# Retimed per-head scan schedule, and the gated-delta output projection started under the last two heads' scans

A Trainium2 kernel in Tile, reviewed for correctness before it was run.

## The reference

~~~python
import math
import jax, jax.numpy as jnp
from jax import lax
import numpy as np
D_MODEL = 1024
BATCH = 1
SEQ = 512
DEPTH = 2
DEC_BATCH = 1
DEC_SEQ = 256
PAST_LEN = 128
N_MIXERS = 2
N_FOURIER_LAYERS = (DEPTH + 1) // 2
N_GDN_LAYERS = DEPTH // 2
FNET_GROUP_DIM = 128
FNET_GROUPS = D_MODEL // FNET_GROUP_DIM
GDN_HEAD_DIM = 128
GDN_HEADS = D_MODEL // GDN_HEAD_DIM
GDN_QK_DIM = GDN_HEADS * GDN_HEAD_DIM
GDN_V_DIM = GDN_HEADS * GDN_HEAD_DIM
GDN_QKV_DIM = 2 * GDN_QK_DIM + GDN_V_DIM
GDN_PROJ_DIM = GDN_QKV_DIM + GDN_V_DIM + 4 * GDN_HEADS
CONV_K = 5
CHUNK = 64
FFN_DIM = ((8 * D_MODEL + 3 * 256 - 1) // (3 * 256)) * 256
EPS = 1e-6
kernel_name = 'hybrid_fnet_gdn_adaln_encoder'
def rmsnorm(x, g):
    xf = x.astype(jnp.float32)
    y = xf * lax.rsqrt(jnp.mean(xf * xf, axis=-1, keepdims=True) + EPS)
    return (y * g.astype(jnp.float32)).astype(x.dtype)
def l2norm(t):
    return t * lax.rsqrt(jnp.sum(t * t, axis=-1, keepdims=True) + EPS)
def fourier_mixer(h, w, b):
    bsz, s, d = h.shape
    hf = h.astype(jnp.float32).reshape(bsz, s, FNET_GROUPS, FNET_GROUP_DIM)
    mixed = jnp.fft.fft2(hf, axes=(1, 3), norm='ortho').real.reshape(bsz, s, d).astype(h.dtype)
    return mixed @ w + b
def centred_depthwise_conv(x, w):
    ch = x.shape[-1]
    return lax.conv_general_dilated(
        x, w[:, None, :].astype(x.dtype), window_strides=(1,),
        padding=[(CONV_K // 2, CONV_K // 2)],
        dimension_numbers=('NWC', 'WIO', 'NWC'), feature_group_count=ch)
def gated_delta_chunked(q, k, v, g, beta):
    bsz, s, nh, dk = q.shape
    dv = v.shape[-1]
    n = s // CHUNK
    def chunkify(t):
        return t.reshape(bsz, n, CHUNK, nh, -1).transpose(0, 3, 1, 2, 4)
    q, k, v = chunkify(q), chunkify(k), chunkify(v)
    g = g.reshape(bsz, n, CHUNK, nh).transpose(0, 3, 1, 2)
    beta = beta.reshape(bsz, n, CHUNK, nh).transpose(0, 3, 1, 2)
    gc = jnp.cumsum(g, axis=-1)
    tril = jnp.tril(jnp.ones((CHUNK, CHUNK), dtype=bool))
    strict = jnp.tril(jnp.ones((CHUNK, CHUNK), dtype=bool), -1)
    diff = gc[..., :, None] - gc[..., None, :]
    decay_mat = jnp.exp(jnp.where(tril, diff, -jnp.inf))
    kb = k * beta[..., None]
    a_mat = jnp.where(strict, jnp.einsum('bhnid,bhnjd->bhnij', kb, k) * decay_mat, 0.0)
    ia = a_mat + jnp.eye(CHUNK, dtype=jnp.float32)
    rhs = jnp.concatenate([v * beta[..., None], kb * jnp.exp(gc)[..., None]], axis=-1)
    sol = lax.linalg.triangular_solve(ia, rhs, left_side=True, lower=True, unit_diagonal=True)
    u, w = sol[..., :dv], sol[..., dv:]
    qk = jnp.einsum('bhnid,bhnjd->bhnij', q, k) * decay_mat
    q_dec = q * jnp.exp(gc)[..., None]
    k_dec = k * jnp.exp(gc[..., -1:] - gc)[..., None]
    g_last = jnp.exp(gc[..., -1])
    def step(state, xs):
        qk_i, qd_i, kd_i, u_i, w_i, gl_i = xs
        delta = u_i - jnp.einsum('bhcd,bhdv->bhcv', w_i, state)
        o = jnp.einsum('bhcd,bhdv->bhcv', qd_i, state) + jnp.einsum('bhij,bhjv->bhiv', qk_i, delta)
        state = state * gl_i[..., None, None] + jnp.einsum('bhcd,bhcv->bhdv', kd_i, delta)
        return state, o
    xs = tuple(jnp.moveaxis(t, 2, 0) for t in (qk, q_dec, k_dec, u, w, g_last))
    s0 = jnp.zeros((bsz, nh, dk, dv), jnp.float32)
    _, o = lax.scan(step, s0, xs)
    return o.transpose(1, 0, 3, 2, 4).reshape(bsz, s, nh, dv)
def gdn_mixer(h, w_in, conv_w, a_log, dt_bias, norm_g, w_out):
    bsz, s, _ = h.shape
    proj = h @ w_in
    qkv = jax.nn.silu(centred_depthwise_conv(proj[..., :GDN_QKV_DIM], conv_w))
    z = proj[..., GDN_QKV_DIM:GDN_QKV_DIM + GDN_V_DIM].astype(jnp.float32).reshape(bsz, s, GDN_HEADS, GDN_HEAD_DIM)
    ab = proj[..., GDN_QKV_DIM + GDN_V_DIM:].astype(jnp.float32).reshape(bsz, s, 4, GDN_HEADS)
    qkv = qkv.astype(jnp.float32)
    q = qkv[..., :GDN_QK_DIM].reshape(bsz, s, GDN_HEADS, GDN_HEAD_DIM)
    k = qkv[..., GDN_QK_DIM:2 * GDN_QK_DIM].reshape(bsz, s, GDN_HEADS, GDN_HEAD_DIM)
    v = qkv[..., 2 * GDN_QK_DIM:].reshape(bsz, s, GDN_HEADS, GDN_HEAD_DIM)
    q = l2norm(q) * (GDN_HEAD_DIM ** -0.5)
    k = l2norm(k)
    g = -jnp.exp(a_log.astype(jnp.float32)) * jax.nn.softplus(ab[:, :, 0:2] + dt_bias.astype(jnp.float32))
    beta = jax.nn.sigmoid(ab[:, :, 2:4])
    o_fwd = gated_delta_chunked(q, k, v, g[:, :, 0], beta[:, :, 0])
    o_bwd = gated_delta_chunked(q[:, ::-1], k[:, ::-1], v[:, ::-1], g[:, ::-1, 1], beta[:, ::-1, 1])[:, ::-1]
    o = o_fwd + o_bwd
    o = o * lax.rsqrt(jnp.mean(o * o, axis=-1, keepdims=True) + EPS) * norm_g.astype(jnp.float32) * jax.nn.silu(z)
    return o.reshape(bsz, s, GDN_V_DIM).astype(h.dtype) @ w_out
def swiglu(h, w_gu, w_down):
    gu = h @ w_gu
    return (jax.nn.silu(gu[..., :FFN_DIM]) * gu[..., FFN_DIM:]) @ w_down
def trunk(x, c, ada_w, ada_b, norm_mix_g, norm_ffn_g, fnet_w, fnet_b, gdn_w_in, gdn_conv_w,
          gdn_a_log, gdn_dt_bias, gdn_norm_g, gdn_w_out, ffn_w_gu, ffn_w_down,
          final_ada_w, final_ada_b, final_norm_g):
    cs = jax.nn.silu(c)
    for layer in range(DEPTH):
        mod = (cs @ ada_w[layer] + ada_b[layer])[:, None, :]
        sh1, sc1, g1, sh2, sc2, g2 = jnp.split(mod, 6, axis=-1)
        h = rmsnorm(x, norm_mix_g[layer]) * (1.0 + sc1) + sh1
        idx = layer // N_MIXERS
        if layer % N_MIXERS == 0:
            y = fourier_mixer(h, fnet_w[idx], fnet_b[idx])
        else:
            y = gdn_mixer(h, gdn_w_in[idx], gdn_conv_w[idx], gdn_a_log[idx], gdn_dt_bias[idx],
                          gdn_norm_g[idx], gdn_w_out[idx])
        x = x + g1 * y
        h = rmsnorm(x, norm_ffn_g[layer]) * (1.0 + sc2) + sh2
        x = x + g2 * swiglu(h, ffn_w_gu[layer], ffn_w_down[layer])
    fmod = (cs @ final_ada_w + final_ada_b)[:, None, :]
    sh, sc = jnp.split(fmod, 2, axis=-1)
    return rmsnorm(x, final_norm_g) * (1.0 + sc) + sh
def setup_inputs(seed: int = 0) -> dict:
    key = jax.random.key(seed)
    ks = jax.random.split(key, 24)
    D = D_MODEL
    def nrm(k, shape, scale):
        return jax.random.normal(k, shape, jnp.float32) * scale
    dt = jnp.exp(jax.random.uniform(ks[13], (N_GDN_LAYERS, 2, GDN_HEADS), jnp.float32,
                                    minval=math.log(1e-3), maxval=math.log(1e-1)))
    return {
        'x_prompt': nrm(ks[0], (BATCH, SEQ, D), 1.0),
        'x_sample': nrm(ks[1], (DEC_BATCH, DEC_SEQ, D), 1.0),
        'c_prompt': nrm(ks[2], (BATCH, D), 1.0),
        'c_sample': nrm(ks[3], (DEC_BATCH, D), 1.0),
        'ada_w': nrm(ks[4], (DEPTH, D, 6 * D), 0.5 * D ** -0.5),
        'ada_b': nrm(ks[5], (DEPTH, 6 * D), 0.02),
        'norm_mix_g': 1.0 + nrm(ks[6], (DEPTH, D), 0.02),
        'norm_ffn_g': 1.0 + nrm(ks[7], (DEPTH, D), 0.02),
        'fnet_w': nrm(ks[8], (N_FOURIER_LAYERS, D, D), D ** -0.5),
        'fnet_b': nrm(ks[9], (N_FOURIER_LAYERS, D), 0.02),
        'gdn_w_in': nrm(ks[10], (N_GDN_LAYERS, D, GDN_PROJ_DIM), D ** -0.5),
        'gdn_conv_w': nrm(ks[11], (N_GDN_LAYERS, CONV_K, GDN_QKV_DIM), CONV_K ** -0.5),
        'gdn_a_log': jnp.log(jax.random.uniform(ks[12], (N_GDN_LAYERS, 2, GDN_HEADS), jnp.float32,
                                                minval=1.0, maxval=16.0)),
        'gdn_dt_bias': dt + jnp.log(-jnp.expm1(-dt)),
        'gdn_norm_g': 1.0 + nrm(ks[14], (N_GDN_LAYERS, GDN_HEAD_DIM), 0.02),
        'gdn_w_out': nrm(ks[15], (N_GDN_LAYERS, GDN_V_DIM, D), GDN_V_DIM ** -0.5),
        'ffn_w_gu': nrm(ks[16], (DEPTH, D, 2 * FFN_DIM), D ** -0.5),
        'ffn_w_down': nrm(ks[17], (DEPTH, FFN_DIM, D), FFN_DIM ** -0.5),
        'final_ada_w': nrm(ks[18], (D, 2 * D), 0.5 * D ** -0.5),
        'final_ada_b': nrm(ks[19], (2 * D,), 0.02),
        'final_norm_g': 1.0 + nrm(ks[20], (D,), 0.02),
    }
def reference(x_prompt, x_sample, c_prompt, c_sample, ada_w, ada_b, norm_mix_g, norm_ffn_g,
              fnet_w, fnet_b, gdn_w_in, gdn_conv_w, gdn_a_log, gdn_dt_bias, gdn_norm_g, gdn_w_out,
              ffn_w_gu, ffn_w_down, final_ada_w, final_ada_b, final_norm_g):
    y_prompt = trunk(x_prompt, c_prompt, ada_w, ada_b, norm_mix_g, norm_ffn_g, fnet_w, fnet_b,
                     gdn_w_in, gdn_conv_w, gdn_a_log, gdn_dt_bias, gdn_norm_g, gdn_w_out,
                     ffn_w_gu, ffn_w_down, final_ada_w, final_ada_b, final_norm_g)
    y_sample = trunk(x_sample, c_sample, ada_w, ada_b, norm_mix_g, norm_ffn_g, fnet_w, fnet_b,
                     gdn_w_in, gdn_conv_w, gdn_a_log, gdn_dt_bias, gdn_norm_g, gdn_w_out,
                     ffn_w_gu, ffn_w_down, final_ada_w, final_ada_b, final_norm_g)
    return (y_prompt, y_sample)
_drawn_inputs = setup_inputs
def setup_inputs(seed=0):
    import zlib
    import numpy as np
    out = dict(_drawn_inputs(seed))
    spreads = {}
    factors = {'norm_mix_g': 7.861,
     'norm_ffn_g': 7.021,
     'fnet_b': 8.0,
     'gdn_norm_g': 25.971,
     'final_norm_g': 9.345,
     'final_ada_b': 2.966}
    for name, (base, spread) in spreads.items():
        noise = np.random.default_rng([zlib.crc32(name.encode()), seed]).standard_normal(out[name].shape)
        drawn = base * np.exp(spread * noise) if base else spread * noise
        out[name] = __import__('jax').numpy.asarray(drawn.astype(out[name].dtype))
    for name, factor in factors.items():
        out[name] = (out[name] * factor).astype(out[name].dtype)
    return out
~~~

## The kernel before

This version passed the check below.

Parts that the change does not touch are left out, as marked.

~~~python
import heapq
import math
from contextlib import ExitStack
from functools import partial
import numpy as np
import concourse.bass as bass
import concourse.tile as tile
from concourse import mybir
from concourse._compat import with_exitstack
F32 = mybir.dt.float32
F32R = mybir.dt.float32r
AF = mybir.ActivationFunctionType
ALU = mybir.AluOpType
AX = mybir.AxisListType
PSUM = bass.MemoryType.PSUM
DRAM = bass.MemoryType.DRAM
P = 128
D = 1024
KC = D // P
S0, S1 = 512, 256
T = S0 + S1
NT = T // P
SEGS = ((0, S0), (S0, S1))
FFN = 2816
HC = FFN // P
H = 8
EPS = 1e-6
PARTS = (((0, 4), (4, 4), (8, 4), (12, 4), (16, 4), (20, 2)), ((0, 2), (2, 4), (6, 4), (10, 4), (14, 4), (18, 4)))
HT = T // 2
HK = KC // 2
NEV0, NEV1 = S0 // 4 + 1, S1 // 4 + 1
BASE = 16
WS = 2
XC = (0, 0, 0, 0, 0, 0)
R2G = (3,)
GROUPS = ((S0, T), (0, 2 * P), (2 * P, S0))
YW = 512
PAIRS = (1, 3, 5)
ST = 4
SGB = 3
M7 = 2
WP = 5
LEVELS = (16, 32, 64)
UN = (P + 1) * P
LANES = NT * P // BASE
LSTEP = BASE * (P + 1)
NEGBIG = -1e30
HOPS = (1150.0, 1300.0, 1500.0, 1400.0, 1300.0, 2080.0, 1150.0, 2700.0)
PLACES = (16100.0, 20200.0, 22900.0, 29400.0, 36200.0)
SCAN = 34100.0
_TAB = {}
def _tables():
    cols = {}
    parts = []
    def add(name, a):
        cols[name] = (sum(p.shape[1] for p in parts), a.shape[1])
        parts.append(a.astype(np.float32))
    i = np.arange(P)
    ph = 2 * np.pi * ((i[:, None] * i[None, :]) % P) / P
# ... lines 60 to 88 left out
COLS = _TAB["cols"]
FCOLS = _TAB["fcols"]
GCOLS = _TAB["n"] - FCOLS
@with_exitstack
def encoder_kernel(
    ctx, tc, x_prompt, x_sample, c_prompt, c_sample, ada_w, ada_b, norm_mix_g, norm_ffn_g, fnet_w, fnet_b,
    gdn_w_in, gdn_conv_w, gdn_a_log, gdn_dt_bias, gdn_norm_g, gdn_w_out, ffn_w_gu, ffn_w_down,
    final_ada_w, final_ada_b, final_norm_g, ident_d, tab_d, y_prompt, y_sample,
):
    nc = tc.nc
    V, A_, G = nc.vector, nc.scalar, nc.gpsimd
    const = ctx.enter_context(tc.tile_pool(name="const", reuse_waits="tile", bufs=1))
    hpool = ctx.enter_context(tc.tile_pool(name="hpool", reuse_waits="tile", bufs=1))
    dram = ctx.enter_context(tc.tile_pool(name="dram", reuse_waits="tile", bufs=1, space=DRAM))
    ident = const.tile([P, P], F32, name="ident")
    nc.sync.dma_start(ident, ident_d)
    ones = const.tile([P, P], F32, name="ones")
    V.memset(ones, 1.0)
    eps = const.tile([P, 1], F32, name="eps")
    V.memset(eps, EPS)
    epsq = const.tile([P, 1], F32, name="epsq")
    V.memset(epsq, P * EPS * EPS)
    def mm(out, lhsT, rhs, start=True, stop=True, **kw):
        return nc.tensor.matmul(out, lhsT, rhs, start=start, stop=stop, **kw)
    def ln_exp_tables(after):
# ... lines 114 to 116 left out
    def weight_pools(stack, order, stg, parts):
        for name in order.split():
            bufs = stg if name == "stg" else parts
            weights[name] = stack.enter_context(tc.tile_pool(name="w" + name, reuse_waits="tile", bufs=bufs, side="right"))
    def split_w(src, into=None):
        n = src.shape[1]
        wh, wl = into or (weights[name].tile([P, HK, P], F32R, name=name) for name in ("wh", "wl"))
# ... lines 124 to 127 left out
    def fetch(w2d, k0, kc, m0):
        stg = weights["stg"].tile([P, KC, P], F32, name="stg")
        if m0 is None:
            nc.sync.dma_start(stg[:, :kc, :], w2d[k0 * P : (k0 + 1) * P, : kc * P].rearrange("p (k n) -> p k n", n=P))
        else:
            nc.sync.dma_start(stg[:, :kc, :], w2d[k0 * P : (k0 + kc) * P, m0 : m0 + P].rearrange("(k p) n -> p k n", p=P))
        return stg
    def load_block(w2d, k0, kc, m0):
        stg = fetch(w2d, k0, kc, m0)
        ah, al = [], []
# ... lines 138 to 144 left out
    def bank(pool, g=None):
        if pool.name == "ppr1":
            return pool.tile([P, SEGS[g][1]], F32, name=f"pr{g}", bufs=2 - g)
        return pool.tile([P, 512], F32, name="pr")
    def passes(ps, w, ah, al, first=True, **kw):
        kc = len(ah)
        for k in range(kc):
            for n, (a, b) in enumerate(((w[0], ah), (w[0], al), (w[1], ah))):
                last = mm(ps, a[k], b[k], start=(first and k == 0 and n == 0), stop=(k == kc - 1 and n == 2), **kw)
            yield last
    def product(pool, w, ah, al, kc, tick=None):
        out = []
        for g, (lo, ln) in enumerate(SEGS):
            ps = bank(pool, g)[:, :ln]
            for last in passes(ps, w, [a[:, lo : lo + ln] for a in ah[:kc]], [a[:, lo : lo + ln] for a in al[:kc]]):
                if tick:
                    tick(ln * 3 * 0.421, last)
            out.append(ps)
        return out
    def split_to(ah, al, src, eng=None):
        A_.copy(ah, src)
        (eng or V).tensor_tensor(al, src, ah.bitcast(F32), ALU.subtract)
    hh = [hpool.tile([P, T], F32R, name=f"hh{c}") for c in range(KC)]
    hl = [hpool.tile([P, T], F32R, name=f"hl{c}") for c in range(KC)]
    modT = const.tile([P, 14, KC, 2], F32, name="modT")
    biasT = const.tile([P, 14 * KC], F32, name="biasT")
    gT = const.tile([P, 50], F32, name="gT")
    cwT = const.tile([P, 120], F32, name="cwT")
    csT = const.tile([P, KC, 32], F32, name="csT")
    amod = const.tile([P, 5, KC, 2], F32, name="amod")
    def load_rows(wk):
        c16 = wk.tile([16, P], F32, name="c16")
# ... lines 177 to 179 left out
        rows = wk.tile([P, P], F32, name="rows")
        nc.scalar.dma_start(rows[0:96, :], ada_b.rearrange("l (s p) -> (l s) p", p=P))
        nc.scalar.dma_start(rows[96:112, :], final_ada_b.rearrange("(s p) -> s p", p=P))
        rows2 = wk.tile([P, P], F32, name="rows2")
# ... lines 184 to 188 left out
        rows3 = wk.tile([P, P], F32, name="rows3")
        nc.scalar.dma_start(rows3[0:120, :], gdn_conv_w.rearrange("l d (s p) -> (l d s) p", p=P))
        return ld, c16, rows, rows2, rows3
    def setup_c(ps_sm, c16):
        V.memset(csT, 0.0)
        pt = ps_sm.tile([P, 512], F32, name="sm")
        nc.tensor.transpose(pt[:, 0:16], c16, ident[:16, :16])
        V.tensor_copy(csT[:, :, 0:2], pt[:, 0:16].rearrange("p (g k) -> p k g", g=2))
    def setup_rows(ps_sm, rows, rows2, rows3):
        pt = ps_sm.tile([P, 512], F32, name="sm")
# ... lines 199 to 204 left out
    def ada_steps(s, ps_sm, apool):
        w2d, c0 = (ada_w[s // 6], (s % 6) * D) if s < 12 else (final_ada_w, (s - 12) * D)
        ps = ps_sm.tile([P, 512], F32, name="sm")
        for k in range(KC):
            if apool:
                at = apool.tile([P, D], F32, name="at")
            else:
                at = weights["stg"].tile([P, KC, P], F32, name="stg").rearrange("p k n -> p (k n)")
            nc.sync.dma_start(at, w2d[k * P : (k + 1) * P, c0 : c0 + D])
            for q in range(4):
                mm(ps[32 * q : 32 * q + 32, 0:256], csT[:, k, :], at[:, q * 256 : (q + 1) * 256],
                   start=(k == 0), stop=(k == KC - 1), tile_position=(0, 32 * q))
            yield
        av = weights["av"].tile([P, 256], F32, name="av")
        V.tensor_copy(av, ps[:, 0:256])
        yield
        pt = ps_sm.tile([P, 512], F32, name="sm")
# ... lines 222 to 230 left out
    def ada(*args):
        for s in args[0]:
            yield from ada_steps(s, *args[1:])
    def advance(gen, n=1000):
        for _ in range(n):
            if next(gen, gen) is gen:
                break
    SH, SC = (0, 3, 6, 9, 12), (1, 4, 7, 10, 13)
    GATE = (2, 5, 8, 11)
    GOFF = (0, 16, 8, 24, 32)
# ... lines 241 to 270 left out
    def norm_h(n, xs, psp, wk, load=True):
        make_amod(n)
        rs = rms_scale(xs, psp, lambda: wk.tile([P, T], F32, name="sq", bufs=4), load)
        for c in range(KC):
            t = modulated(n, c, xs[c], rs, wk.tile([P, T], F32, name="nt", bufs=2))
# ... lines 276 to 280 left out
    def norm_blocks(n, xs, psp, wk, ext, early, load=True, pairs=False):
        def scratch():
            return wk.tile([P, T], F32R, name="g").bitcast(F32)
        make_amod(n)
        rs = rms_scale(xs, psp, scratch, load, pairs)
        eh = hh + [ext.tile([P, T], F32R, name=f"eh{i}") for i in range(6)]
        el = hl + [ext.tile([P, T], F32R, name=f"el{i}") for i in range(6)]
# ... lines 288 to 322 left out
    def gate_up(wgu, ms, blocks, psp, wk):
# ... lines 324 to 329 left out
        def left(m):
# ... lines 331 to 334 left out
            s1 = wk.tile([P, HK, P], F32, name="s1", bufs=WS)
# ... lines 336 to 344 left out
        def keep(dst, ps):
            with tc.high_priority():
                A_.copy(dst, ps[:, :HT])
        def run(jobs):
            gens = [passes(ps[:, :HT], w, *blocks[n], first, skip_group_check=True) for n, w, ps, first in jobs]
            for _ in zip(*gens):
# ... lines 351 to 367 left out
        sg = [wk.tile([P, T], F32, name="sg", bufs=SGB) for _ in ms]
        up = [wk.tile([P, T], F32, name="up", bufs=2) for _ in ms]
        m7 = [wk.tile([P, HT], F32, name="m7", bufs=M7) for _ in ms]
# ... lines 371 to 387 left out
    def gate_up_whole(wgu, m, plain, psp, wk):
# ... lines 389 to 394 left out
        sg = wk.tile([P, T], F32, name="sg", bufs=SGB)
# ... lines 396 to 399 left out
        return sg
    def residual(x, ps, gate, m):
        for g, (lo, ln) in enumerate(SEGS):
            V.scalar_tensor_tensor(x[:, lo : lo + ln], ps[g], modT[:, gate, m, g : g + 1], x[:, lo : lo + ln],
                                   ALU.mult, ALU.add)
    LO, HI = slice(0, HT), slice(HT, T)
    def right(sgs, gt, first):
        def pair():
            return tuple(gt.tile([P, T], F32R, name="g") for _ in range(2))
# ... lines 409 to 418 left out
    def down4(l, c0, m0, rights, xs, psp, wk):
        w2d = ffn_w_down[l]
        def fetch2(m):
            stg = weights["stg"].tile([P, KC, P], F32, name="stg")
# ... lines 423 to 430 left out
        def parts(src):
            wh, wl = (four(weights[name].tile([P, HK, P], F32R, name=name)) for name in ("wh", "wl"))
# ... lines 433 to 436 left out
        def left():
# ... lines 438 to 441 left out
            s1 = four(wk.tile([P, HK, P], F32, name="s1", bufs=WS))
# ... lines 443 to 473 left out
        def shared(row):
            def fn(i, ps):
                m = m0 + 2 * row + i
                t = wk.tile([P, HT], F32, name="m7", bufs=M7)
# ... lines 478 to 488 left out
    def ffn(l, blocks, first, xs, psp, wk, gt, between, last, done):
# ... lines 490 to 499 left out
        def pair():
            return tuple(gt.tile([P, T], F32R, name="g") for _ in range(2))
# ... lines 502 to 544 left out
    xd = dram.tile([KC, P, T], F32, name="xd")
    with ExitStack() as l0:
        weight_pools(l0, "stg wh wl", ST + 2, WP)
        xpool = l0.enter_context(tc.tile_pool(name="xpool0", reuse_waits="tile", bufs=1))
        xa = xpool.tile([P, KC, T], F32, name="x")
        xs = [xa[:, c] for c in range(KC)]
        psm = l0.enter_context(tc.tile_pool(name="psm0", reuse_waits="tile", bufs=2, space=PSUM))
        weights["av"] = l0.enter_context(tc.tile_pool(name="avp", reuse_waits="tile", bufs=1))
        ap0 = l0.enter_context(ExitStack())
        apool = ap0.enter_context(tc.tile_pool(name="apool", reuse_waits="tile", bufs=3))
        with ExitStack() as fs:
            pbig = fs.enter_context(tc.tile_pool(name="pbig0", reuse_waits="tile", bufs=3, space=PSUM))
            fp = fs.enter_context(tc.tile_pool(name="fp", reuse_waits="tile", bufs=1))
            wk = fs.enter_context(tc.tile_pool(name="fwk", reuse_waits="tile", bufs=2))
            ld, *rows = load_rows(wk)
            pairs = ((0, 2), (1, 3), (4, 5))
            xt = [fp.tile([P, D], F32, name="xt", bufs=8) for j in range(NT)]
            ftab = fp.tile([P, FCOLS], F32, name="ftab")
# ... lines 563 to 567 left out
            even = [fp.tile([P, D], F32, name=f"even{i}") for i in range(3)]
            odd = [fp.tile([P, D], F32, name=f"odd{i}") for i in range(3)]
            for i, (a, b) in enumerate(pairs):
                ss = wk.tile([P, 2], F32, name="ss")
# ... lines 572 to 580 left out
                for j in (a, b):
                    pt = pbig.tile([P, 1024], F32, name="big")
# ... lines 583 to 590 left out
            NC, NS = S0 // 2 + S1 // 2 + 2, S0 // 2 + S1 // 2 - 2
# ... lines 592 to 595 left out
            for c in range(KC):
                pcs.append(fp.tile([P, NC + NS], F32, name="xt", bufs=8))
                ps = pbig.tile([P, 1024], F32, name="big")
# ... lines 599 to 614 left out
            shs = fp.tile([P, KC, 2], F32, name="shs")
# ... lines 616 to 618 left out
            for c in range(KC):
# ... lines 620 to 625 left out
                pf = pbig.tile([P, 1024], F32, name="big")
# ... lines 627 to 630 left out
                cs_ = wk.tile([P, NC + NS], F32, name="cs_")
                A_.copy(cs_[:, NC:], pf[:, 512 : 512 + NS])
                A_.copy(cs_[:, :NC], pf[:, :NC])
                mx = wk.tile([P, T], F32, name="mx")
# ... lines 635 to 644 left out
        with ExitStack() as fs:
            fp = fs.enter_context(tc.tile_pool(name="fp2", reuse_waits="tile", bufs=1))
            ppr = fs.enter_context(tc.tile_pool(name="ppr0", reuse_waits="tile", bufs=6, space=PSUM))
            advance(ada((2,), psm, apool))
            steps = ada((4, 3), psm, apool)
            gb = fp.tile([P, KC, 2], F32, name="gb")
# ... lines 651 to 658 left out
        with ExitStack() as fs:
            wk = fs.enter_context(tc.tile_pool(name="wk0", reuse_waits="tile", bufs=1))
            gt = fs.enter_context(tc.tile_pool(name="gt0", reuse_waits="tile", bufs=14))
            ex = fs.enter_context(ExitStack())
            ext = ex.enter_context(tc.tile_pool(name="ext0", reuse_waits="tile", bufs=1))
            ppr = fs.enter_context(tc.tile_pool(name="ppr0b", reuse_waits="tile", bufs=6, space=PSUM))
# ... lines 665 to 671 left out
            nk = ex.enter_context(tc.tile_pool(name="nk0", reuse_waits="tile", bufs=1))
            norm_h(2, xs, ppr, nk)
    ogd = dram.tile([H, P, T], F32, name="ogd")
    ga = ctx.enter_context(tc.tile_pool(name="ga", reuse_waits="tile", bufs=1))
    gcd = dram.tile([H, 2 * NT * P], F32, name="gcd")
    with ExitStack() as gs:
        gp = gs.enter_context(tc.tile_pool(name="gp", reuse_waits="tile", bufs=1))
        weight_pools(gs, "wh stg wl", 2, 4)
        dgp = gs.enter_context(tc.tile_pool(name="dgp", reuse_waits="tile", bufs=2, space=DRAM))
        psm = gs.enter_context(tc.tile_pool(name="psm1", reuse_waits="tile", bufs=3, space=PSUM))
        pax = gs.enter_context(tc.tile_pool(name="pax1", reuse_waits="tile", bufs=2, space=PSUM))
        ppr = gs.enter_context(tc.tile_pool(name="ppr1", reuse_waits="tile", bufs=1, space=PSUM))
        win = gdn_w_in[0]
        gtab = gp.tile([P, GCOLS], F32, name="gtab")
# ... lines 686 to 691 left out
        def work(name="wa", bufs=2):
            return ga.tile([P, T + 2], F32, name=name, bufs=bufs)
        pad_shape, head_shape = [P, T + 6], [P, T]
        al = gp.tile([P, 16], F32, name="al")
        nc.sync.dma_start(al, gdn_a_log[0].rearrange("a h -> (a h)").partition_broadcast(P))
        dtb = gp.tile([P, 16], F32, name="dtb")
# ... lines 698 to 708 left out
        abk = gp.tile([P, NT, 32], F32, name="uu")
        for j in range(NT):
            pt = psm.tile([P, 512], F32, name="sm")
# ... lines 712 to 714 left out
        lg = gp.tile([P, NT, 32], F32, name="rl")
# ... lines 716 to 718 left out
        gg = gp.tile([P, NT, 16], F32, name="tmp")
        V.scalar_tensor_tensor(gg, abk[:, :, 0:16], 0.0, lg[:, :, 0:16], ALU.max, ALU.add)
        V.scalar_tensor_tensor(gg, gg, -1.0, al.unsqueeze(1).to_broadcast([P, NT, 16]), ALU.mult, ALU.mult)
        ngml = gp.tile([P, NT, 16], F32, name="ngml")
        V.scalar_tensor_tensor(ngml, abk[:, :, 16:32], 0.0, lg[:, :, 16:32], ALU.min, ALU.subtract)
        gc = gp.tile([P, NT, 16], F32, name="gc")
        pt = psm.tile([P, 512], F32, name="sm")
# ... lines 726 to 730 left out
        gch = gp.tile([P, H, 2, NT], F32, name="gch")
# ... lines 732 to 734 left out
        tot = gp.tile([P, NT, 16], F32, name="tot")
        V.tensor_copy(tot, pt[:, 96:192].rearrange("p (t h) -> p t h", h=16))
        kds = gp.tile([P, NT, 16], F32, name="kds")
# ... lines 738 to 740 left out
        neg = gp.tile([P, NT, 16], F32, name="neg")
        A_.activation(neg, gc, AF.Exp)
        V.tensor_scalar(neg, neg, -1.0, None, ALU.mult)
        pt = psm.tile([P, 512], F32, name="sm")
        nc.tensor.transpose(pt[:96, :P], gch.rearrange("p h d t -> p (h d t)"), ident)
        gcr = gp.tile([P, 4, P], F32, name="xx")[:96, 0]
        V.tensor_copy(gcr, pt[:96, :P])
        nc.sync.dma_start(gcd.rearrange("h (r i) -> (h r) i", i=P), gcr)
        def fetch_gc(h):
            raw = gp.tile([P, 2, NT, P], F32, name="raw")
# ... lines 751 to 757 left out
        solved = [dgp.tile([NT * UN], F32, name=f"solved{i}", bufs=1) for i in range(2)]
# ... lines 759 to 764 left out
        def silu_factor(e, src):
            V.tensor_scalar(e, src, -44.0, None, ALU.max)
            A_.activation(e, e, AF.Exp, scale=-1.0)
            A_.activation(e, e, AF.Ln, bias=1.0)
            A_.activation(e, e, AF.Exp, scale=-1.0)
        line = {"now": 0.0, "n": 0, "due": []}
        scanned = set()
        def at_time(t, fn):
            line["n"] += 1
            heapq.heappush(line["due"], (t, line["n"], fn))
        def run_next():
            t, _, fn = heapq.heappop(line["due"])
            with tc.issue_after(line["ins"]):
                fn()
        def tick(ns, ins):
            line["ins"] = ins.ins
            line["now"] += ns
            while line["due"] and line["due"][0][0] <= line["now"]:
                run_next()
        def drain():
            while line["due"]:
                line["now"] = max(line["now"], line["due"][0][0])
                run_next()
        def run(gen):
            def step():
                wait = next(gen, None)
                if wait is not None:
                    at_time(line["now"] + wait, step)
            return step
        pad = ga.tile(pad_shape, F32, name="pad")
        V.memset(pad[:, 0:2], 0.0)
        V.memset(pad[:, S0 + 2 : S0 + 4], 0.0)
        V.memset(pad[:, T + 4 : T + 6], 0.0)
        def conv_block(h, which, pool, tag, bufs):
            if (h, which) == (0, 1):
                pq = pk0
                pq.append(bank(ppr, 1))
                lo, ln = SEGS[1]
                for last in passes(pq[1], wk0, [a[:, lo : lo + ln] for a in hh], [a[:, lo : lo + ln] for a in hl]):
                    tick(T * 3 * 0.421, last)
            else:
                wb = load_block(win, 0, KC, which * D + h * P)
                pq = product(ppr, wb, hh, hl, KC, tick)
            wc = [cwT[:, d * 24 + which * 8 + h : d * 24 + which * 8 + h + 1] for d in range(5)]
            acc = work()
            with tc.high_priority():
                A_.copy(pad[:, 2 : 2 + S0], pq[0])
                A_.copy(pad[:, S0 + 4 : T + 4], pq[1])
                A_.activation(acc[:, :S0], pq[0], AF.Copy, scale=wc[2])
                A_.activation(acc[:, S0 + 2 :], pq[1], AF.Copy, scale=wc[2])
            G.memset(acc[:, S0 : S0 + 2], 0.0)
            for d in (0, 1, 3, 4):
                V.scalar_tensor_tensor(acc, pad[:, d : d + T + 2], wc[d], acc, ALU.mult, ALU.add)
            e = work("we")
            silu_factor(e, acc)
            out = pool.tile(head_shape, F32, name=tag, bufs=bufs)
# ... lines 821 to 823 left out
        def feat_norm(src, sq, rs):
            A_.activation(sq, src, AF.Square)
            for lo, ln in SEGS:
                ps = pax.tile([P, 512], F32, name="ax")
# ... lines 828 to 833 left out
        NB = 3
        def pairwise(lhs, rhs, done, transpose=False):
            for b0 in range(0, NT, NB):
                pt = pax.tile([P, 512], F32, name="ax")
# ... lines 838 to 845 left out
        def token_major(src, name):
            out = gp.tile([P, NT, P], F32, name=name, bufs=2)
            pairwise(src, None, lambda b0, ps: A_.copy(out[:, b0 : b0 + NB], ps), transpose=True)
            return out
        def both(ap, n=NT):
            return ap.unsqueeze(1).to_broadcast([P, 2, n, P])
        def prepare(h):
            def col(t, d, j):
                return t[:, j, d * 8 + h : d * 8 + h + 1]
            raw = raws[h]
            base = line["now"]
            kT = conv_block(h, 1, gp, "kT", 2)
            qd = gp.tile([P, 2, NT, P], F32, name="qd", bufs=2)
            A_.activation(qd, raw, AF.Exp)
            pm = gp.tile([P, 2, NT, P], F32, name="pm", bufs=2)
# ... lines 861 to 865 left out
            at = gp.tile([P, NT, P], F32, name="at", bufs=2)
            V.tensor_tensor(at, pm[:, 0], pm[:, 1], ALU.add)
            out = {"pm": pm, "qd": qd, "at": at, "kT": kT}
            def norm_k():
                rs = feat_norm(kT, work()[:, :T], work("we")[:, :T])
                V.tensor_tensor(kT, kT, rs, ALU.mult)
            def chunk_kk():
                pairwise(kT, kT, lambda b0, ps: V.tensor_tensor(at[:, b0 : b0 + NB], ps, at[:, b0 : b0 + NB], ALU.mult))
                atd = dgp.tile([NT * UN], F32, name="atd")
                nc.sync.dma_start(dram_full(atd), at)
                out["cc"] = solve(h, atd)
                siblings(out, LEVELS[0])
                out["kk"] = token_major(kT, "kk")
            def decay_q():
                V.tensor_tensor(qd, qd, both(tiles6(qT)), ALU.mult)
            def chunk_kq():
                pairwise(kT, qT, lambda b0, ps: V.tensor_tensor(pm[:, :, b0 : b0 + NB], both(ps, NB), pm[:, :, b0 : b0 + NB], ALU.mult))
            def values():
                out["vk"] = token_major(vT, "vk")
            for t, fn in zip(PLACES, (norm_k, chunk_kk, decay_q, chunk_kq, values)):
                at_time(base + t, fn)
            at_time(base + SCAN, run(scan(h, out)))
            qT = conv_block(h, 0, ga, "qT", 2)
            out["qT"] = qT
            if h < H - 1:
                raws.append(fetch_gc(h + 1))
            vT = conv_block(h, 2, ga, "vT", 1)
            wb = load_block(win, 0, KC, 3 * D + h * P)
            pz = product(ppr, wb, hh, hl, KC, tick)
            e = work("we")[:, :T]
            zs = gp.tile([P, T], F32, name="zs", bufs=2)
            with tc.high_priority():
                for g, (lo, ln) in enumerate(SEGS):
                    A_.copy(zs[:, lo : lo + ln], pz[g])
            silu_factor(e, zs)
            V.tensor_tensor(zs, e, zs, ALU.mult)
            out["zs"] = zs
        def solve(h, atd):
            se = V
            uu = gp.tile([LANES, 2, BASE * BASE], F32, name="uu")
            nc.sync.dma_start(uu[:, 0].rearrange("p (a b) -> p a b", b=BASE), dram_lanes(atd))
            V.tensor_copy(uu[:, 1], uu[:, 0][:, ::-1])
            u4 = uu.rearrange("p d (a b) -> p d a b", b=BASE)
            rl = gp.tile([LANES, 2, BASE * BASE], F32, name="rl")
            V.tensor_copy(rl, eye16.unsqueeze(1).to_broadcast([LANES, 2, BASE * BASE]))
            r4 = rl.rearrange("p d (a b) -> p d a b", b=BASE)
            tmp = gp.tile([LANES, BASE * BASE // 2], F32, name="tmp")
# ... lines 913 to 919 left out
            V.tensor_tensor(uu[:, 0], uu[:, 0], eye16, ALU.subtract)
            nc.sync.dma_start(dram_lanes(solved[h % 2]), uu[:, 0].rearrange("p (a b) -> p a b", b=BASE))
            cc = gp.tile([P, NT, P], F32, name="cc", bufs=2)
            nc.sync.dma_start(cc, dram_full(solved[h % 2]))
            return cc
        def siblings(src, lv):
            src["am"] = gp.tile([P, NT, P], F32, name="am")
            G.tensor_tensor(src["am"], src["at"], mask(f"L{lv}", NT), ALU.mult)
        def invert(src):
            cc = src["cc"]
            rr = gp.tile([P, 2, NT, P], F32, name="rr")
            halves = range(0, NT, NB)
            for lv in LEVELS:
                am = src["am"]
                r2 = gp.tile([P, NT, P], F32, name="r2")
                for b0 in halves:
                    (G if b0 in R2G else V).tensor_tensor(r2[:, b0 : b0 + NB], cc[:, b0 : b0 + NB], mask(f"B{lv}", NB), ALU.mult)
                if lv != LEVELS[0]:
                    yield HOPS[0]
                t1 = {}
                for b0 in halves:
                    pt = psm.tile([P, 512], F32, name="sm")
                    for i in range(NB):
                        nc.tensor.transpose(pt[:, i * P : (i + 1) * P], cc[:, b0 + i], ident)
                    t1[b0] = gp.tile([P, NB, P], F32, name="t1", bufs=3)
                    V.tensor_tensor(t1[b0], tiles6(pt[:, : NB * P]), mask(f"A{lv}", NB), ALU.mult)
                if lv == LEVELS[-1]:
                    for d in range(2):
                        G.affine_select(rr[:, d], cc, pattern=[[0, NT], [1 - 2 * d, P]], compare_op=ALU.is_ge, fill=0.0,
                                        base=0, channel_multiplier=2 * d - 1)
                yield HOPS[1]
                zz = {}
                for b0 in halves:
                    pt = psm.tile([P, 512], F32, name="sm")
                    for i in range(NB):
                        mm(pt[:, i * P : (i + 1) * P], am[:, b0 + i], t1[b0][:, i])
                    zz[b0] = gp.tile([P, NB, P], F32, name="t1", bufs=3)
                    A_.copy(zz[b0], tiles6(pt[:, : NB * P]))
                if lv != LEVELS[-1]:
                    siblings(src, 2 * lv)
                yield HOPS[2]
                for b0 in halves:
                    cm = cc[:, b0 : b0 + NB]
                    pt = psm.tile([P, 512], F32, name="sm")
# ... lines 964 to 967 left out
                    else:
                        hp = P // 2
                        A_.copy(rr[:hp, 0, b0 : b0 + NB, hp:], tiles6(pt[:hp, : NB * P])[:, :, hp:])
                        A_.copy(rr[hp:, 1, b0 : b0 + NB, :hp], tiles6(pt[hp:, : NB * P])[:, :, :hp])
            return rr
        def scan(h, src):
            pm, qd, kT, kk = src["pm"], src["qd"], src["kT"], src["kk"]
            def col(t, d, j):
                return t[:, j, d * 8 + h : d * 8 + h + 1]
            rr = yield from invert(src)
            vk, zs = src["vk"], src["zs"]
            st = gp.tile([P, 2 * NT - 4, P], F32, name="st")
            yy = gp.tile([P, 2 * NT, P], F32, name="yy")
            orders = ((0, (0, 1, 2, 3)), (1, (3, 2, 1, 0)), (0, (4, 5)), (1, (5, 4)))
            slot, total = {}, 0
            for stp in range(4):
                live = [(d, od[stp]) for d, od in orders if stp < len(od)]
                more = sum(stp + 1 < len(od) for _, od in orders)
                first, total = total, total + len(live)
                slot.update({dj: first + i for i, dj in enumerate(live)})
                def group(lhs, rhs, n):
                    ps = psm.tile([P, 512], F32, name="sm")
# ... lines 990 to 992 left out
                if stp:
                    yield HOPS[3]
                    pk = group(lambda d, j: kT[:, j * P : (j + 1) * P], lambda i: st[:, first - 4 + i], len(live))
                    xx = gp.tile([P, 4, P], F32, name="xx")
                    for i, (d, j) in enumerate(live):
                        V.scalar_tensor_tensor(xx[:, i], pk[:, i], col(neg, d, j), vk[:, j], ALU.mult, ALU.add)
                    xin = lambda i: xx[:, i]
                else:
                    xin = lambda i: vk[:, live[i][1]]
                yield HOPS[4]
                py = group(lambda d, j: rr[:, d, j], xin, len(live))
                yk = gp.tile([P, 4, P], F32, name="yk") if more else None
                for i, (d, j) in enumerate(live[:more]):
                    A_.activation(yk[:, i], py[:, i], AF.Copy, scale=col(kds, d, j))
                A_.copy(yy[:, first:total], py)
                if more:
                    yield HOPS[5]
                    pu = group(lambda d, j: kk[:, j], lambda i: yk[:, i], more)
                    if stp == 0:
                        A_.copy(st[:, :more], pu)
                    else:
                        for i, (d, j) in enumerate(live[:more]):
                            V.scalar_tensor_tensor(st[:, total - 4 + i], st[:, first - 4 + i], col(tot, d, j), pu[:, i], ALU.mult, ALU.add)
            yield HOPS[6]
            firsts = {(d, od[0]) for d, od in orders}
            ob = gp.tile([P, T], F32, name="ob")
            for b0 in range(0, NT, NB):
                po = psm.tile([P, 512], F32, name="sm")
                for j in range(b0, b0 + NB):
                    ops = []
                    for d in range(2):
                        if (d, j) not in firsts:
                            ops.append((st[:, slot[d, j] - 4], qd[:, d, j]))
                        ops.append((yy[:, slot[d, j]], pm[:, d, j]))
                    for i, (a, b) in enumerate(ops):
                        mm(po[:, (j - b0) * P : (j - b0 + 1) * P], a, b, start=(i == 0), stop=(i == len(ops) - 1))
                A_.copy(ob[:, b0 * P : (b0 + NB) * P], po[:, : NB * P])
            flat = "p t i -> p (t i)"
            sq = gp.tile([P, 2 * NT, P], F32, name="yy")
            so, sq = sq[:, :NT].rearrange(flat), sq[:, NT:].rearrange(flat)
            A_.activation(sq, src["qT"], AF.Square, scale=P * math.sqrt(EPS))
            A_.activation(so, ob, AF.Square)
            G.tensor_tensor(so, so, sq, ALU.add)
            yield HOPS[7]
            rs = gp.tile([P, 2, NT, P], F32, name="rr")[:, 0].rearrange(flat)
            for lo, ln in SEGS:
                ps = psm.tile([P, 512], F32, name="sm")
# ... lines 1040 to 1044 left out
            if h < H - 1:
                nc.sync.dma_start(ogd[h], zs)
            else:
                split_to(hh[h], hl[h], zs)
            scanned.add(h)
        for h in range(H):
            prepare(h)
        while H - 2 not in scanned:
            run_next()
        for h in range(H - 1):
            ob = work()[:, :T]
            nc.sync.dma_start(ob, ogd[h])
            split_to(hh[h], hl[h], ob)
        xs = [ga.tile(pad_shape, F32, name="pad"), *(ga.tile(head_shape, F32, name=n, bufs=b) for n, b in (("qT", 2), ("vT", 1))),
              work("we"), work("we"), work(), work()]
        xs = [x[:, :T] for x in xs]
        for m in range(KC - 1):
            nc.sync.dma_start(xs[m], xd[m])
            po = product(ppr, load_block(gdn_w_out[0], 0, H - 1, m * P), hh, hl, H - 1, tick)
            residual(xs[m], po, GATE[2], m)
        drain()
    with ExitStack() as l1:
        weight_pools(l1, "stg wh wl", ST, WP)
        xs.append(ga.tile([P, T], F32, name="qT", bufs=2))
        w7 = load_block(gdn_w_out[0], 0, H, (KC - 1) * P)
        nc.sync.dma_start(xs[-1], xd[KC - 1])
        ppr = l1.enter_context(tc.tile_pool(name="ppr2", reuse_waits="tile", bufs=8, space=PSUM))
        wk = l1.enter_context(tc.tile_pool(name="wk1", reuse_waits="tile", bufs=1))
        gt = l1.enter_context(tc.tile_pool(name="gt1", reuse_waits="tile", bufs=14))
        eps_ = l1.enter_context(ExitStack())
        ext = eps_.enter_context(tc.tile_pool(name="ext1", reuse_waits="tile", bufs=1))
        po = product(ppr, w7, hh, hl, H)
        residual(xs[-1], po, GATE[2], KC - 1)
        wh, wl = load_block(gdn_w_out[0], H - 1, KC - 1, None)
        for m in range(KC - 1):
            po = product(ppr, (wh[m : m + 1], wl[m : m + 1]), hh[H - 1 :], hl[H - 1 :], 1)
            residual(xs[m], po, GATE[2], m)
        blocks, first = norm_blocks(3, xs, ppr, gt, ext, lambda plain: gate_up_whole(ffn_w_gu[1], 0, plain, ppr, wk), False, True)
        make_amod(4)
        def finish(c0, gh, gl, silu):
            eps_.close()
            fk = l1.enter_context(tc.tile_pool(name="fk", reuse_waits="tile", bufs=1))
            ld = ln_exp_tables(silu)
            cn = len(gh)
            wide = [h[:, : HK * P].rearrange("p (k n) -> p k n", n=P) for h in hh[HK:] + hh[:HK]]
            widel = [h[:, : HK * P].rearrange("p (k n) -> p k n", n=P) for h in hl[HK:] + hl[:HK]]
            shb = fk.tile([P, 2, D], F32, name="shb")
            dg = fk.tile([P, 2, KC, P], F32, name="dg")
            for g in range(2):
                for u in range(2):
                    pt = bank(ppr)
                    for m in range(4):
                        mm(pt[:, m * P : (m + 1) * P], modT[:, SH[4], 4 * u + m, g : g + 1].to_broadcast([P, P]), ident)
# ... lines 1098 to 1100 left out
            rs = fk.tile([P, NT], F32, name="rsf")
            def turn(x, a, out, m):
                n = x.shape[1]
                pt = bank(ppr)[:, :n]
                for j in range(0, n, P):
                    mm(pt[:, j : j + P], x[:, j : j + P], a)
                (A_.copy if m % 2 else V.tensor_copy)(out, pt.rearrange("p (j i) -> p j i", i=P))
            def scale(y, acc, sq, g, j0, nj):
                ps = bank(ppr)
                for j in range(nj):
                    for i, a in enumerate((acc, sq)):
# ... lines 1112 to 1116 left out
                for u in range(0, D, YW):
                    for j in range(nj):
# ... lines 1119 to 1124 left out
                        row = (j0 + j) * P - g * S0
                        nc.sync.dma_start((y_sample if g else y_prompt)[0, row : row + P, u : u + YW], v)
            w, later = [], []
            for n, (lo, hi) in enumerate(GROUPS):
                g, j0, nj = int(lo >= S0), lo // P, (hi - lo) // P
                y = fk.tile([P, 2, D], F32, name="y", bufs=3)
                acc = fk.tile([P, 2 * P], F32, name="acc", bufs=2)[:, : hi - lo]
                for m in range(KC):
                    if n == 0:
                        stg = fetch(ffn_w_down[1], c0, cn, m * P)
                        w.append(split_w(stg[:, :cn], (wide[m], widel[m])))
                    wh, wl = w[m]
                    po = bank(ppr)[:, : hi - lo]
                    for _ in passes(po, ([wh[:, k] for k in range(cn)], [wl[:, k] for k in range(cn)]),
                                    [a[:, lo:hi] for a in gh], [a[:, lo:hi] for a in gl]):
                        pass
                    x = xs[m][:, lo:hi]
                    V.scalar_tensor_tensor(x, po, modT[:, GATE[3], m, g : g + 1], x, ALU.mult, ALU.add)
                    sq = acc if m == 0 else fk.tile([P, 2 * P], F32, name="sqf", bufs=2)[:, : hi - lo]
                    A_.activation(sq, x, AF.Square)
# ... lines 1145 to 1148 left out
                    later = [partial(turn, x, dg[:, g, m], y[:, :nj, m * P : (m + 1) * P], m)]
                later.append(partial(scale, y, acc, sq, g, j0, nj))
            for fn in later:
                fn()
            return True
        ffn(1, blocks, first, xs, ppr, wk, gt, lambda: None, finish, None)
_INS = ['x_prompt', 'x_sample', 'c_prompt', 'c_sample', 'ada_w', 'ada_b', 'norm_mix_g', 'norm_ffn_g', 'fnet_w', 'fnet_b',
        'gdn_w_in', 'gdn_conv_w', 'gdn_a_log', 'gdn_dt_bias', 'gdn_norm_g', 'gdn_w_out', 'ffn_w_gu', 'ffn_w_down',
        'final_ada_w', 'final_ada_b', 'final_norm_g']
_OUTS = [((1, S0, D), 'float32'), ((1, S1, D), 'float32')]
def kernel(**inputs):
# ... lines 1160 to 1165 left out
    for name, a in host:
        arrays[f"in_{name}_dram"] = a
        args.append(nc.dram_tensor(f"in_{name}_dram", a.shape, mybir.dt.from_np(a.dtype), kind="ExternalInput").ap())
    for i, (shape, dtype) in enumerate(_OUTS):
        args.append(nc.dram_tensor(f"out_{i}_dram", shape, mybir.dt.from_np(np.dtype(dtype)), kind="ExternalOutput").ap())
    with tile.TileContext(nc) as tc:
        encoder_kernel(tc, *args)
    r = _run(nc, [arrays], core_ids=[0])
    return tuple(r.results[0][f"out_{i}_dram"] for i in range(len(_OUTS)))
~~~

## The change

The change gives the scan more time at three hops, starts it slightly later, and requests the `rr` tile only at the level that fills it. At the end of the heads, PE used to have no product work while head 6's scan finished. Now the gated outputs of heads 0 to 5 are loaded at once, and three partial sums of the output projection (both segments of block 0, the first segment of block 1) advance one head at a time between the remaining scan steps. Head 6 is added when its scan is done, and the remaining blocks follow as before.

~~~diff
--- before.py
+++ after.py
@@ -44,11 +44,11 @@
 UN = (P + 1) * P
 LANES = NT * P // BASE
 LSTEP = BASE * (P + 1)
 NEGBIG = -1e30
-HOPS = (1150.0, 1300.0, 1500.0, 1400.0, 1300.0, 2080.0, 1150.0, 2700.0)
+HOPS = (1950.0, 1300.0, 1500.0, 1400.0, 1300.0, 2080.0, 1150.0, 4500.0, 1900.0)
 PLACES = (16100.0, 20200.0, 22900.0, 29400.0, 36200.0)
-SCAN = 34100.0
+SCAN = 35000.0
 _TAB = {}
 def _tables():
     cols = {}
     parts = []
@@ -926,9 +926,8 @@
             src["am"] = gp.tile([P, NT, P], F32, name="am")
             G.tensor_tensor(src["am"], src["at"], mask(f"L{lv}", NT), ALU.mult)
         def invert(src):
             cc = src["cc"]
-            rr = gp.tile([P, 2, NT, P], F32, name="rr")
             halves = range(0, NT, NB)
             for lv in LEVELS:
                 am = src["am"]
                 r2 = gp.tile([P, NT, P], F32, name="r2")
@@ -943,8 +942,9 @@
                         nc.tensor.transpose(pt[:, i * P : (i + 1) * P], cc[:, b0 + i], ident)
                     t1[b0] = gp.tile([P, NB, P], F32, name="t1", bufs=3)
                     V.tensor_tensor(t1[b0], tiles6(pt[:, : NB * P]), mask(f"A{lv}", NB), ALU.mult)
                 if lv == LEVELS[-1]:
+                    rr = gp.tile([P, 2, NT, P], F32, name="rr")
                     for d in range(2):
                         G.affine_select(rr[:, d], cc, pattern=[[0, NT], [1 - 2 * d, P]], compare_op=ALU.is_ge, fill=0.0,
                                         base=0, channel_multiplier=2 * d - 1)
                 yield HOPS[1]
@@ -998,9 +998,9 @@
                         V.scalar_tensor_tensor(xx[:, i], pk[:, i], col(neg, d, j), vk[:, j], ALU.mult, ALU.add)
                     xin = lambda i: xx[:, i]
                 else:
                     xin = lambda i: vk[:, live[i][1]]
-                yield HOPS[4]
+                yield HOPS[4 if stp else 8]
                 py = group(lambda d, j: rr[:, d, j], xin, len(live))
                 yk = gp.tile([P, 4, P], F32, name="yk") if more else None
                 for i, (d, j) in enumerate(live[:more]):
                     A_.activation(yk[:, i], py[:, i], AF.Copy, scale=col(kds, d, j))
@@ -1048,19 +1048,43 @@
                 split_to(hh[h], hl[h], zs)
             scanned.add(h)
         for h in range(H):
             prepare(h)
-        while H - 2 not in scanned:
-            run_next()
-        for h in range(H - 1):
+        def gated(h):
             ob = work()[:, :T]
             nc.sync.dma_start(ob, ogd[h])
             split_to(hh[h], hl[h], ob)
-        xs = [ga.tile(pad_shape, F32, name="pad"), *(ga.tile(head_shape, F32, name=n, bufs=b) for n, b in (("qT", 2), ("vT", 1))),
-              work("we"), work("we"), work(), work()]
-        xs = [x[:, :T] for x in xs]
-        for m in range(KC - 1):
-            nc.sync.dma_start(xs[m], xd[m])
+        w01 = [load_block(gdn_w_out[0], 0, H - 1, m * P) for m in range(2)]
+        for h in range(H - 2):
+            gated(h)
+        def back(t):
+            xs.append(t[:, :T])
+            nc.sync.dma_start(xs[-1], xd[len(xs) - 1])
+        xs = []
+        back(ga.tile(pad_shape, F32, name="pad"))
+        back(work("we"))
+        jobs = [(bank(ppr, g), w01[m], *SEGS[g]) for m, g in ((0, 0), (0, 1), (1, 0))]
+        ready = [passes(ps, w, [a[:, lo : lo + ln] for a in hh[: H - 1]], [a[:, lo : lo + ln] for a in hl[: H - 1]],
+                        skip_group_check=True) for ps, w, lo, ln in jobs]
+        def onward():
+            for (_, _, _, ln), gen in zip(jobs, ready):
+                tick(ln * 3 * 0.421, next(gen))
+        for h in range(H - 2):
+            onward()
+        while H - 2 not in scanned:
+            line["now"] = max(line["now"], line["due"][0][0])
+            run_next()
+        gated(H - 2)
+        for t in (work("we"), *(ga.tile(head_shape, F32, name=n, bufs=b) for n, b in (("qT", 2), ("vT", 1))), work(), work()):
+            back(t)
+        onward()
+        residual(xs[0], [jobs[0][0], jobs[1][0]], GATE[2], 0)
+        lo, ln = SEGS[1]
+        ps = bank(ppr, 1)
+        for last in passes(ps, w01[1], [a[:, lo : lo + ln] for a in hh[: H - 1]], [a[:, lo : lo + ln] for a in hl[: H - 1]]):
+            tick(ln * 3 * 0.421, last)
+        residual(xs[1], [jobs[2][0], ps], GATE[2], 1)
+        for m in range(2, KC - 1):
             po = product(ppr, load_block(gdn_w_out[0], 0, H - 1, m * P), hh, hl, H - 1, tick)
             residual(xs[m], po, GATE[2], m)
         drain()
     with ExitStack() as l1:
~~~

## The check

The check is the build for the chip, then a run in the instruction-level simulator with its race detector on. The run must end, and the outputs must be finite and agree with the reference within bounds. The ways it can end:

A. it passes
B. a data race: two accesses to the same memory (SBUF, PSUM or DRAM) that nothing orders, a PSUM bank conflict among them
C. a semaphore race: a wait that different increments can meet, or an increment or clear that is not ordered with a wait and can change what the wait sees
D. deadlock or hang: instructions wait on each other for ever, whether the build finds the cycle, the simulator stops, or the run times out
E. NaN or inf turns up in an output or on the way
F. wrong values: finite, but they differ from the reference by more than the check allows
G. a read of memory that was never written or still holds another tile's data, or an access out of bounds
H. the build refuses the kernel: no space, an operand or instruction that the hardware rules do not allow, or a check of the builder such as low-precision accumulation
I. the chip stops the program with an error

## The review, before the run

**Order of the `rr` tag (one slot, riskiest).** Each scan uses it twice: the inverse in `invert`, then `rs` after `HOPS[7]`. If head h+1's inverse were written first, `rs` of head h would wait for head h+1's last `py`. At the tail that closes a cycle. `gated(6)` needs `rs(6)`, the seventh `onward()` needs `gated(6)`, and `issue_after` puts scan 7's later PE work behind that `onward()`.

Take u = 256·3·0.421 = 323.328 ns. A product ticks eight times by 2u, then eight times by u, so a head lasts 96u.
- Steady state: the scan starts at base+110u, first writes `rr` at 146u, runs `po` at 224u and `rs` at 238u. The next head's `rr` comes at 96+146 = 242u, after 238u.
- Tail: the prepares end at 768u with scan 6 due at 771.33u. The six `onward()` calls tick to 798u.
  - Scan 6 fires at 773, 778, 785, 790 and 795, runs `po` at 798.56 and finishes at 812.47u.
  - Scan 7 fires at 781, 786, 791 and 798, then 802.02 and 806.66, and reaches `rr` at 812.69u.
  - `rs(6)` is traced first by about 70 ns, and the `while` loop exits there.

The margin is thin, but the numbers are fixed constants, so the order holds. Moving the `rr` tile() call changes no slot order, since the slot is taken at the first write.

**`qd` and `pm` (two slots).** Head h+2 writes them at base+216u, now before `po(h)` is traced at 224u; formerly `po` came at 213u. The write must wait for `po(h)`. `po(h)` needs `st`, `yy`, `pm`, `qd` of head h, an `sm` bank, and the q product's matmuls of head h+2. None of these needs `qd(h+2)` or `pm(h+2)`, so this is a delay and not a cycle.

Other recycled tags keep their order. `kT(h)` is last read at 214u, before 216u. `qT(h)` is read at 224u, before 240u. `am(h)` is last read at 152u, before 160u; `zs`, `cc` and `yy` have more room.

**Heads ready for `gated(0..5)`.** Scan 5 ends at 480+238 = 718u, before 768u, so every `ogd[h]` write precedes its read. `hh[0..5]` are overwritten after the last traced product that reads their old contents, and Tile orders that reuse. `hh[6]` is written before the seventh `onward()`, which is the k=6 pass.

**PSUM.** The three jobs take `pr0`, `pr1`, `pr0`, exactly bufs 2 and 1. Scans use only `sm` and `values` uses `ax`, so no other work touches these banks. Per the Trainium skill, PSUM — Partial Sum Buffer, a first matmul clears written-bits only in its own bank and quadrants; each open sum has its own bank. Each generator yields seven times: six calls in the loop and one after. `stop` falls on k=6, before `residual`. The second `pr1` follows `residual(xs[0], ...)`.

**Weights.** `w01` holds two blocks of two `wh` and two `wl` tiles, filling the four slots of each. Block 2 takes each of block 0's slots after both of its sums have last read it.

**Residual buffers.** Seven tiles: `pad`, `we`, `we`, `qT`, `vT`, `wa`, `wa`. `back` appends and then loads `xd[len(xs) - 1]`, so indices match. `qT` is reused after scan 6 is traced. `values(7)` reads `vT` at 785u, before its reuse. The seven `gated` buffers on `wa` are transient and precede the last two.

**Events.** The `while` loop advances `line["now"]`, and scan 6 stays in the heap until it finishes, so the heap cannot be empty there. `HOPS[8]` exists. `rr` is assigned on the last level before its uses.

**Numerics and shapes.** The three-term split products and the head order are unchanged. `residual` receives 512- and 256-column tiles. No new tag or larger buffer appears.

The place that deserves the least trust is the 70 ns ordering of `rs(6)` against `rr(7)`.

Chances: A 87%, B 2%, C 1%, D 6%, E 0.5%, F 1%, G 1%, H 1%, I 0.5%.

Forecast: A.

## The result

The version passed the check. It also gave the right result on a Trainium2 chip.

## An earlier try

An earlier version of this change deadlocked:

~~~text
DeadlockException: Deadlock detected!
Tile pr1_12509 (needed by I-12510, InstMatmult from kernel.py::112) is waiting for a slot of tag 'pr1' (without tag= or offset=, a tile's tag is its name) of pool 'ppr1' (bufs=1); all of that tag's slots are held by pr1_12263.
Tile stg_12718 (needed by I-12719, InstDMACopy from kernel.py::133) is waiting for a slot of tag 'stg' (without tag= or offset=, a tile's tag is its name) of pool 'wstg' (bufs=2); all of that tag's slots are held by stg_12559, stg_12642.
Tile wh_12565 (needed by I-12567, InstTensorCopy from kernel.py::125) is waiting for a slot of tag 'wh' (without tag= or offset=, a tile's tag is its name) of pool 'wwh' (bufs=4); all of that tag's slots are held by wh_12210, wh_12216, wh_12220, wh_12561.
Tile pr0_12569 (needed by I-12570, InstMatmult from kernel.py::112) is waiting for a slot of tag 'pr0' (without tag= or offset=, a tile's tag is its name) of pool 'ppr1' (bufs=2); all of that tag's slots are held by pr0_12262, pr0_12264.
[cut]
~~~

From that version to this one:

~~~diff
--- before.py
+++ after.py
@@ -1050,35 +1050,38 @@
         for h in range(H):
             prepare(h)
         def gated(h):
             ob = work()[:, :T]
             nc.sync.dma_start(ob, ogd[h])
             split_to(hh[h], hl[h], ob)
         w01 = [load_block(gdn_w_out[0], 0, H - 1, m * P) for m in range(2)]
         for h in range(H - 2):
             gated(h)
-        xs = [ga.tile(pad_shape, F32, name="pad"), *(ga.tile(head_shape, F32, name=n, bufs=b) for n, b in (("qT", 2), ("vT", 1))),
-              work("we"), work("we"), work(), work()]
-        xs = [x[:, :T] for x in xs]
-        for m in range(KC - 1):
-            nc.sync.dma_start(xs[m], xd[m])
+        def back(t):
+            xs.append(t[:, :T])
+            nc.sync.dma_start(xs[-1], xd[len(xs) - 1])
+        xs = []
+        back(ga.tile(pad_shape, F32, name="pad"))
+        back(work("we"))
         jobs = [(bank(ppr, g), w01[m], *SEGS[g]) for m, g in ((0, 0), (0, 1), (1, 0))]
         ready = [passes(ps, w, [a[:, lo : lo + ln] for a in hh[: H - 1]], [a[:, lo : lo + ln] for a in hl[: H - 1]],
                         skip_group_check=True) for ps, w, lo, ln in jobs]
         def onward():
             for (_, _, _, ln), gen in zip(jobs, ready):
                 tick(ln * 3 * 0.421, next(gen))
         for h in range(H - 2):
             onward()
         while H - 2 not in scanned:
             line["now"] = max(line["now"], line["due"][0][0])
             run_next()
         gated(H - 2)
+        for t in (work("we"), *(ga.tile(head_shape, F32, name=n, bufs=b) for n, b in (("qT", 2), ("vT", 1))), work(), work()):
+            back(t)
         onward()
         residual(xs[0], [jobs[0][0], jobs[1][0]], GATE[2], 0)
         lo, ln = SEGS[1]
         ps = bank(ppr, 1)
         for last in passes(ps, w01[1], [a[:, lo : lo + ln] for a in hh[: H - 1]], [a[:, lo : lo + ln] for a in hl[: H - 1]]):
             tick(ln * 3 * 0.421, last)
         residual(xs[1], [jobs[2][0], ps], GATE[2], 1)
         for m in range(2, KC - 1):
             po = product(ppr, load_block(gdn_w_out[0], 0, H - 1, m * P), hh, hl, H - 1, tick)
~~~

## Which parts matter

Each of these was run through the same check:

- the change without its part at lines 48 to 50 (from `HOPS = (1150.0, 1300.0, 1500.0, 1400.0, 1300.0, 2080.0, 1150.0, 2700.0`) of the kernel before: was refused by the build ("IndexError: tuple index out of range /   line 783, in tick: run_next() /   line 778, in run_next: fn()")
- the change without its part at lines 930 to 930 (from `rr = gp.tile([P, 2, NT, P], F32, name="rr")`) of the kernel before: passed the check
- the change without its part at lines 1058 to 1062 (from `xs = [ga.tile(pad_shape, F32, name="pad"), *(ga.tile(head_shape, F32, `) of the kernel before: gave wrong values ("output 0 (1, 512, 1024): relative error 1.120e+00 (under 2e-2 is asked for); farthest at (0, 411, 151): 80.55663299560547 for -80.34062957763672 / output 1 (1, 256, 1024): relative error 1.126e+00 (under 2e-2 is asked for); farthest at (0, 127, 112): -48.11207580566406 for 64.98993682861328")

## Why

**Long-lived tiles on the `wa` tag decide the tail.** `work()` has two slots. `ob = work()[:, :T]` in `gated` is short-lived, while `xs[5]` and `xs[6]` stay in use into the last stage. In this version all seven `gated` calls stand before the last two `work()` in `for t in (work("we"), ... work(), work()):`. Every `ob` therefore gets its slot before those two are held for good.

The earlier try had the opposite order for `gated(6)`:
- `xs[5]` and `xs[6]` were first written by `nc.sync.dma_start(xs[m], xd[m])`. This stood before `jobs`, and `gated(H - 2)` stood later still.
- The `ob` of `gated(6)` then waits for `xs[5]` or `xs[6]`.
- The release of either needs its `residual`, and the products for those need `pr0` and `pr1`.
- Those banks belong to `jobs`, whose k=6 pass needs `hh[6]`, which `gated(6)` writes. That closes the cycle.

The printed waits fit. `pr0_12262`, `pr1_12263` and `pr0_12264` have consecutive numbers, in the order of `((0, 0), (0, 1), (1, 0))`. In code order they stand before `ps = bank(ppr, 1)` and the `product` calls. The later `pr1_12509` and `pr0_12569` wait for them, so none of the three was ever released. The message is cut before any `wa` wait, and the fix also moved one `we`, `qT` and `vT`. The `wa` link is therefore read from the code and not from the message.

**Order of the `rr` tag.** With u = 256·3·0.421 ns, scan 6 reaches `rs` at 812.47u and scan 7 reaches its `rr` at 812.69u. Scan 6 is traced first and the `while` loop exits there. The order rests on fixed constants, with about 70 ns to spare.

A `HOPS[7]` of 4600 would put scan 7's `rr` first in code. `rs(6)` would then wait for scan 7's last `py`. That `py` is placed by `issue_after` behind the seventh `onward()`, which needs `gated(6)`. This would be a cycle by the code; not run.

**Position of the `rr` call.** A tile takes its slot at its first write, so the call's place should not matter. The run with line 930 kept passed, but it also kept the new call at the last level. It shows only that an extra request that is never written did no harm here. The old placement alone was not run.

**Contents of `hh`.** `hh[0]` to `hh[5]` are filled before the six `onward()` calls and `hh[6]` before the seventh, so pass k reads head k. The run without lines 1058 to 1062 keeps `def gated(h):` but loses every call to it. `hh[0]` to `hh[6]` then still hold the earlier normalised input, and the errors are 1.120 and 1.126. That run tests the presence of the calls and not the schedule.

**Open sums.** The three sums use three separate banks, exactly the slots of `pr0` (two) and `pr1` (one). The second `pr1` is requested after `residual(xs[0], ...)`, which reads and frees the first. A fourth early sum would have had no bank; not run.

**Not settled.** The run without the `HOPS` and `SCAN` lines stopped with `IndexError: tuple index out of range`, because the code indexes `HOPS[8]`. It says nothing about whether the old delays are safe. No run isolates the move of `wa` from the moves of `we`, `qT` and `vT`.

## On a chip

The version also gave the right result on a Trainium2 chip, so correctness is not left open for that run. Whether the new `HOPS` and `SCAN` delays match the chip's real timing, and whether the change saves time there, rests on nothing shown.

## The review in hindsight

The forecast was right. The step that decided it is "The seven `gated` buffers on `wa` are transient and precede the last two." The earlier try broke exactly this order and deadlocked. The count of banks, "exactly bufs 2 and 1", is the other half: the printed deadlock has later `pr0` and `pr1` requests waiting for tiles that match those three.

The timeline for `rr` recomputes to the same numbers, 812.47u against 812.69u. The claim that moving the `rr` call changes no slot order is in line with the run that kept line 930, though that run does not test the old placement alone.

One real weakness is the weighting. The `wa` order got half a sentence and no consequence was named, although the same kind of cycle that the review spelled out for `rr` runs through it. `ob` would wait for `xs[5]` or `xs[6]`, these for their `residual`, that for `pr0` or `pr1`, and those for `gated(6)`. The place named as least trusted was reached only with these constants: the version without the new constants fell to an index error first.

## What to carry to other kernels

When work is moved earlier, list for each tag which tiles live long and which are scratch, and check that every scratch tile that the release of the long-lived ones depends on is first written before they fill the slots. Here the version with the two long-lived `wa` loads ahead of the last `gated` deadlocked, and the version with those two behind it passed. Check also that a sum left open holds no PSUM bank that the work needed to finish it depends on. A run with a part removed proves only what it reaches: an index error says nothing about the delays it was meant to test.
